# Two-layer modulated network: Strassen feed-forward blocks around an attention, LRU and Fourier mixer

A Trainium2 kernel in Tile, and a series of changes to it. Each change is traced through the code, then its result is given.

The kernel runs `DEPTH` = 2 layers, each with a feed-forward block, a mixer and a second feed-forward block, over 640 columns held as two halves of 320. Most fp32 weight products are made from a high and a low F32R part with three matmuls per step, and most gate and up products use a seven-product Strassen scheme whose column sums come from the generator `sums`. Weights arrive by DMA in five raw tags, are split by ScalarE and VectorE into arenas, and return tag and arena through `low` and `done`; short-lived halves rotate through `NTMP` = 4 tmp tiles. `slot` hands out a credit of time after many products to the queues `bg` and `bg2`, the generators and the modulation steps. Tile orders the engines from reads and writes in code order under `tc.manual_schedule()`, while the Python queues decide where in that order each piece of work is emitted.

## The inputs

The reference program's inputs, by name, type and shape:

~~~text
x_prompt: float32 [1, 128, 1024]
x_sample: float32 [1, 512, 1024]
c: float32 [1, 1024]
cache_k: float32 [1, 2, 128, 2, 64]
cache_v: float32 [1, 2, 128, 2, 64]
state_lru: float32 [1, 2, 2, 512]
c_ctx: float32 [1024]
w_ada: float32 [2, 1024, 9216]
b_ada: float32 [2, 9216]
norm_w: float32 [2, 3, 1024]
final_norm_w: float32 [1024]
ffn1_wg: float32 [2, 1024, 2816]
ffn1_wu: float32 [2, 1024, 2816]
ffn1_wd: float32 [2, 2816, 1024]
ffn2_wg: float32 [2, 1024, 2816]
ffn2_wu: float32 [2, 1024, 2816]
ffn2_wd: float32 [2, 2816, 1024]
w_in: float32 [2, 1024, 2304]
w_branch_gate: float32 [2, 1024, 3072]
b_branch_gate: float32 [2, 3072]
attn_sink: float32 [2, 8]
w_attn_out: float32 [2, 512, 1024]
conv_w: float32 [2, 4, 512]
conv_b: float32 [2, 512]
lru_wa: float32 [2, 2, 8, 64, 64]
lru_ba: float32 [2, 2, 512]
lru_wi: float32 [2, 2, 8, 64, 64]
lru_bi: float32 [2, 2, 512]
lru_lambda: float32 [2, 2, 512]
w_lru_out: float32 [2, 512, 1024]
w_fourier_out: float32 [2, 512, 1024]
w_o: float32 [2, 1024, 1024]
~~~

## The kernel

This version passes the check below. Parts that the changes do not touch are left out, as marked.

~~~python
from collections import deque
from itertools import chain
import numpy as np
import concourse.bacc as bacc
import concourse.bass as bass
import concourse.tile as tile
from concourse import mybir
from concourse.bass_utils import run_bass_kernel_spmd
F32 = mybir.dt.float32
F32R = mybir.dt.float32r
BF = mybir.dt.bfloat16
AF = mybir.ActivationFunctionType
OP = mybir.AluOpType
AX = mybir.AxisListType
D, DEPTH, SEQ, LS, T, HT = 1024, 2, 128, 512, 640, 320
NK = 8
THIRDS = [(0, 6), (6, 8), (14, 8)]
EPS = 1e-6
XW, CW = 648, 644
PIECES = {0: [(0, 128, 0), (128, 320, 1)], 1: [(320, 640, 1)]}
SEGS = ((0, 0, 128), (131, 128, 512))
_SM = {}
# ... lines 23 to 29 left out
    return n
NSM = _sm_layout()
ON_PE = ("PP", "PP", "PV", "PV", "PV", "PV", "PV", "PV")
CVD = 2
WARM = (20, 13, 1, 1, 8)
ON_POOL = (0, 4)
PUMPS = (2, 5)
AHEAD = 4
FILL = 32
NGATE = 2
NTMP = 4
LRU_AT = {"a": {0: 0, 4: 1}, "f": {2: 2, 5: 3}, "r": {}}
WA = [f"WA{i}" for i in range(8)]
MM = 0.147
PROD = 12 * MM
COST = {512: 0.65, 640: 0.78, 1024: 1.22, "sums": 1.3}
def classical(l, s):
    return 6 if (l, s) == (0, 0) else 4
def _plan():
    out = []
    c = lambda *key, w=1024: out.append(("c", key, w))
    for l in range(DEPTH):
        for s in (0, 2):
            if s == 2:
# ... lines 54 to 74 left out
                for d in range(8):
                    c(l, "wo", d)
            for f0, nf in THIRDS:
                n = classical(l, s) if f0 == 0 else 0
                for f in range(f0, f0 + n):
                    c(l, s, "g", f)
                    c(l, s, "u", f)
                for f in range(f0 + n, f0 + nf, 2):
                    out.append(("s", (l, s, "g", f), 1024))
                    out.append(("s", (l, s, "u", f), 1024))
                for d in range(8):
                    c(l, s, "d", f0, d, w=nf * 128)
    return out
PLAN = _plan()
second = lambda key: key[:3] + (key[3] + 1,)
LOADS = [x for kind, key, w in PLAN for x in ([(key, w)] if kind == "c" else [(key, w), (second(key), w)])]
STORED = [k for k, _ in LOADS if k[1] != "ft"]
WROW = {k: i for i, k in enumerate(STORED)}
NPE_ADA = 16
class Core:
    def __init__(self, tc, pools, io):
        self.tc, self.nc, self.io = tc, tc.nc, io
        self.sb, self.ps, self.dr = pools
        self.n_dma = self.n_split = self.n_done = self.step = 0
        self.raw, self.w, self.arena = {}, {}, {}
        self.free_arenas = []
        self.raw_free = [f"raw{i}" for i in range(5)]
        self.ada_max = 1
        self.ada_ready = []
        self.ntmp, self.odd = 0, None
        self.ring, self.nring = list(range(8)), 0
        self.ada = []
        self.later = None
        self.uid = 0
        self.paced, self.gen, self.t4, self.bg2 = False, None, None, deque()
        self.bg, self.credit = deque(), 0.0
    def t(self, tag, shape, dt=F32, name="t"):
        self.uid += 1
        return self.sb.tile(shape, dt, name=f"{name}_{self.uid}", tag=tag)
# ... lines 114 to 117 left out
    def tmp(self, w=HT):
        if self.odd is not None:
            t, self.odd = self.odd, None
            return t[:, HT:HT + w]
# ... lines 122 to 124 left out
    def pair(self, d):
        t = self.t(f"X{d // 2}", [128, 2, T], F32, "x")
        return [t[:, 0, :], t[:, 1, :]]
    def pump(self, n=99, loads=99):
        nc = self.nc
        while self.n_dma < len(LOADS) and loads:
            if len(self.raw_free) <= (max(0, self.ada_max - len(self.ada_ready)) if self.ada else 0):
                break
            loads -= 1
            key, w = LOADS[self.n_dma]
            tag = self.raw_free.pop(0)
            r = self.t(tag, [128, 1032], F32, "raw")
            self.raw[key] = (r, tag)
            src = self.io["ft"] if key[1] == "ft" else self.io["w"][WROW[key], :, :w]
            nc.sync.dma_start(r[:, :w], src)
            self.n_dma += 1
        self.steps(n)
# ... lines 142 to 165 left out
        def low():
            nc.vector.tensor_tensor(t[:, 1, :w], r[:, :w], t[:, 0, :w].bitcast(F32), op=OP.subtract)
            self.w[key] = t
            self.raw_free.append(tag)
            self.pump(0)
# ... lines 171 to 177 left out
    def operand(self, key):
# ... lines 179 to 184 left out
        L, R = slice(0, 512), slice(512, 1024)
        tt = nc.vector.tensor_tensor
        def split(name, src, w=1024, tag=None):
            if name == "e":
                a = next((a for a in ("WE0", "WE1") if a not in self.arena.values()), None)
                if a is None:
                    return False
                self.arena[key, name] = a
                t = self.t(a, [128, 2, 512], F32R, "w")
            else:
                t = self.arena_for(key, (key, name))
                if t is None:
                    return False
            nc.scalar.activation(t[:, 0, :w], src, AF.Copy)
            def low():
                tt(t[:, 1, :w], src, t[:, 0, :w].bitcast(F32), op=OP.subtract)
                self.w[key, name] = t
                if tag:
                    self.raw_free.append(tag)
            self.bg.append((COST[w], low))
            return True
# ... lines 206 to 233 left out
    def place(self, key):
# ... lines 235 to 244 left out
        if s == "q":
            free.sort(key=lambda a: a not in WA[4:7])
        elif s == 2:
            free.sort(key=lambda a: a in WA[:4])
        return free[0] if free else None
    def get(self, key):
        while key not in self.w:
            if self.bg and (key in self.arena or self.operand_blocked()):
                self.work()
                continue
            if self.later and key in self.arena:
                self.later.popleft()()
                continue
            n = self.n_done
            self.pump(1)
            assert self.n_done > n, (key, self.free_arenas, self.arena)
        return self.w[key]
    def work(self):
        c, f = self.bg.popleft()
        self.credit -= c
        f()
    def slot(self, cost, time=PROD, ada=0, early=0):
        self.paced = True
        self.credit = min(self.credit + time - cost, time)
        for _ in range(len(self.bg)):
            if self.credit < self.bg[0][0] / 2:
                break
            self.work()
        def mod(n):
            while n > 0 and self.credit > 0 and self.ada_ready:
                self.ada_step(1)
                self.credit -= 2 * COST[1024]
                n -= 1
        mod(early)
        while self.gen and self.credit > 0:
            if not next(self.gen):
                self.gen = None
            self.credit -= 1.35
        while len(self.bg) < 3:
            n = self.n_done
            s = self.n_split < len(PLAN) and PLAN[self.n_split][0] == "s" and self.step in (2, 3)
            if s and self.credit < COST["sums"] / 2:
                break
            self.pump(1)
            if self.n_done == n:
                break
            if s:
                self.credit -= COST["sums"]
        while self.t4 and self.credit > 0.4:
            if next(self.t4, None) is None:
                self.t4 = None
            self.credit -= 0.9
        while self.bg2 and self.credit > self.bg2[0][0] / 2:
            self.work2()
        mod(ada)
        self.paced = False
    def work2(self):
        c, f = self.bg2.popleft()
        self.credit -= c
        f()
    def flush(self):
        while self.gen and next(self.gen):
            pass
        self.gen = None
    def operand_blocked(self):
        if self.n_split == len(PLAN) or PLAN[self.n_split][0] == "c":
            return False
        key = PLAN[self.n_split][1]
        return self.step in (2, 3) and (key, "  ea"[self.step]) not in self.w
    def clear(self):
        while self.bg:
            self.work()
        while self.bg2:
            self.work2()
    def done(self, key):
        del self.w[key]
        a = self.arena.pop(key)
        if not a.startswith("WE"):
            self.free_arenas.append(a)
    def mm3(self, out, wt, c0, x, first, last):
        mm = self.nc.tensor.matmul
        wh, wl = wt[:, 0, c0:c0 + 128], wt[:, 1, c0:c0 + 128]
        mm(out, wh, x[0], start=first, stop=False)
        mm(out, wh, x[1], start=False, stop=False)
        mm(out, wl, x[0], start=False, stop=last)
    def banks(self, n):
        out = [self.ring[(self.nring + i) % len(self.ring)] for i in range(n)]
        self.nring = (self.nring + n) % len(self.ring)
        return out
    def use_banks(self, ring):
        if sorted(ring) != sorted(self.ring):
            self.ring, self.nring = list(ring), 0
    def gemm(self, key, n, rhs, half, c0=0, bank=None):
        wt = self.get(key)
        o = self.bank[self.banks(1)[0] if bank is None else bank][:, :HT]
        for k in range(n):
            hi, lo = rhs(k)
            s = slice(half * HT, half * HT + HT)
            self.mm3(o, wt, c0 + k * 128, (hi[:, s], lo[:, s]), k == 0, k == n - 1)
        return o
    def strassen(self, key, base, post):
        o = [self.bank[base + n][:, :HT] for n in range(4)]
        h0, h1 = slice(0, HT), slice(HT, 2 * HT)
        hs = lambda k, s: (self.hh[k][:, s], self.hl[k][:, s])
        b11, b21 = lambda j: hs(j, h0), lambda j: hs(j + 4, h0)
        b22, t4 = lambda j: hs(j + 4, h1), lambda j: hs(j, h1)
        t = lambda n: lambda j: self.T[n, j]
        prods = (("a", 0, b11, 0), ("b", 0, t(2), 1), ("c", 0, t(3), 2), ("c", 1, t(1), 3),
                 ("a", 1, b21, 0), ("e", 0, t4, 2), ("b", 1, b22, 3))
        for n, (part, c, x, b) in enumerate(prods):
            wt = self.get((key, part))
            if part == "e" and self.t4:
                for _ in self.t4:
                    pass
                self.t4 = None
            for j in range(4):
                c0 = c * 512 + j * 128
                wh, wl = wt[:, 0, c0:c0 + 128], wt[:, 1, c0:c0 + 128]
                xh, xl = x(j)
                for i, (w, v) in enumerate(((wh, xh), (wh, xl), (wl, xh))):
                    self.nc.tensor.matmul(o[b], w, v, start=n < 4 and j + i == 0, stop=j == 3 and i == 2,
                                          skip_group_check=True)
            if n in (3, 4, 5, 6):
                self.done((key, part))
            post[n](o)
    def hr(self, k):
        return self.hh[k], self.hl[k]
    def gemm_h(self, key, half, bank=None):
        return self.gemm(key, NK, self.hr, half, bank=bank)
    def mod(self, l, i, ty, cond, d):
        return self.mods[:, l, ty, cond, i * 8 + d:i * 8 + d + 1]
# ... lines 376 to 378 left out
    def queue_ada(self, l, i, types):
        for ty in types:
            for d in range(8):
                self.ada.append((l, i, ty, d))
    def ada_load(self):
        while self.ada and self.raw_free and len(self.ada_ready) < self.ada_max:
            l, i, ty, d = self.ada.pop(0)
            tag = self.raw_free.pop(0)
            r = self.t(tag, [128, 1032], F32, "ra")[:, :D]
            self.nc.sync.dma_start(r, self.io["ada"][l * 72 + (i * 3 + ty) * 8 + d])
            self.ada_ready.append((l, i, ty, d, r, tag))
    def ada_step(self, n):
        for _ in range(n):
            self.ada_load()
            if not self.ada_ready:
                return
            l, i, ty, d, r, tag = self.ada_ready.pop(0)
            for c in range(2):
                self.nc.vector.scalar_tensor_tensor(
                    self.junk, r, 1.0, self.rows[:, c, :], op0=OP.mult, op1=OP.mult,
                    accum_out=self.mods[:, l, ty, c, i * 8 + d:i * 8 + d + 1])
            self.raw_free.append(tag)
            if d == 7:
                self.fin_ada(l, i, ty, 0, 8)
            self.ada_load()
    def ada_until(self, l, i, ty):
        while any(a[:3] == (l, i, ty) for a in self.ada) or any(a[:3] == (l, i, ty) for a in self.ada_ready):
            self.ada_step(1)
    def fin_ada(self, l, i, ty, d0, n):
        nc = self.nc
# ... lines 409 to 418 left out
    def stats(self, d, half):
# ... lines 420 to 423 left out
        else:
            q = self.tmp()
            nc.scalar.activation(q, self.x[d][:, s], AF.Square)
            nc.vector.tensor_tensor(self.acc[half], self.acc[half], q, op=OP.add)
    def accsplit(self, half):
        nc = self.nc
        t = self.tmp2(F32R)
        self.ahi, self.alo = t[:, :HT], t[:, HT:]
        nc.scalar.activation(self.ahi, self.acc[half], AF.Copy)
        nc.vector.tensor_tensor(self.alo, self.acc[half], self.ahi.bitcast(F32), op=OP.subtract)
    def ones_mm(self):
        mm = self.nc.tensor.matmul
        o = self.bank[self.banks(1)[0]][:, :HT]
        mm(o, self.ones, self.ahi, start=True, stop=False)
        mm(o, self.ones, self.alo, start=False, stop=True)
        return o
    def post(self, *sums):
        nc = self.nc
        ms, r0, r1, r2 = ([self.tmp() for _ in sums] for _ in range(4))
        each = [(j, half, o) for j, (half, o) in enumerate(sums)]
        for j, half, o in each:
            nc.vector.tensor_scalar(ms[j], o, 1.0 / D, EPS, op0=OP.mult, op1=OP.add)
        for j, half, o in each:
            nc.scalar.activation(r0[j], o, AF.Abs_reciprocal_sqrt, scale=1.0 / D, bias=self.eps)
        for j, half, o in each:
            nc.vector.tensor_tensor(r1[j], r0[j], r0[j], op=OP.mult)
        for j, half, o in each:
            nc.vector.scalar_tensor_tensor(r2[j], r1[j], -0.5, ms[j], op0=OP.mult, op1=OP.mult)
        for j, half, o in each:
            nc.vector.scalar_tensor_tensor(self.rstd[half], r2[j], 1.5, r0[j], op0=OP.add, op1=OP.mult)
    def hmake(self, l, i, half, ks, pumps=(), low1=None):
        nc = self.nc
        for ty in (0, 1):
            self.ada_until(l, i, ty)
        todo = [(k, h) for k in ks for h in ((half,) if half in (0, 1) else half)]
        hx = {}
        sl = lambda h: slice(h * HT, h * HT + HT)
        def pre(j):
            k, half = todo[j]
            hx[j] = self.tmp()
            nc.gpsimd.tensor_tensor(hx[j], self.x[k][:, sl(half)], self.rstd[half], op=OP.mult)
        def high(j):
            k, half = todo[j]
            h = hx[j]
            for a, b, c in PIECES[half]:
                p = h[:, a - half * HT:b - half * HT]
                if c == 0:
                    nc.scalar.activation(p, p, AF.Identity, bias=self.mod(l, i, 0, c, k), scale=self.mod(l, i, 1, c, k))
                else:
                    nc.vector.tensor_scalar(p, p, self.mod(l, i, 1, c, k), self.mod(l, i, 0, c, k),
                                            op0=OP.mult, op1=OP.add)
            nc.scalar.activation(self.hh[k][:, sl(half)], h, AF.Copy)
        def low(j):
            k, half = todo[j]
            e = low1 if low1 and half else nc.vector
            e.tensor_tensor(self.hl[k][:, sl(half)], hx[j], self.hh[k][:, sl(half)].bitcast(F32), op=OP.subtract)
        n = len(todo)
        for j in range(min(n, 3)):
            pre(j)
        for j in range(n + 1):
            if j < n:
                high(j)
                if j + 3 < n:
                    pre(j + 3)
            if j:
                low(j - 1)
                while self.later:
                    self.later.popleft()()
                if j - 1 in pumps:
                    self.later = deque()
                    self.pump(1)
        self.later = None
    def yout(self, half, ks):
        nc = self.nc
        for k in ks:
            y = self.tmp()
            s = slice(half * HT, half * HT + HT)
# ... lines 501 to 503 left out
    def xadd(self, l, i, d, half, o):
        nc = self.nc
        for a, b, c in PIECES[half]:
            nc.vector.scalar_tensor_tensor(self.x[d][:, a:b], o[:, a - half * HT:b - half * HT],
                                           self.mod(l, i, 2, c, d), self.x[d][:, a:b], op0=OP.mult, op1=OP.add)
    def tail(self, l, i, key, n, rhs, ahead):
        nc = self.nc
        self.ada_until(l, i, 2)
        nxt = (l, i + 1) if i < 2 else (l + 1, 0)
        fin = nxt[0] == DEPTH
        if not fin:
            for ty in (0, 1):
                self.ada_until(*nxt, ty)
        def prod(d, half):
            o = self.gemm(key(d), n, rhs, half)
            if half == 1:
                self.done(key(d))
            return o
        def evac(d, half, o):
            self.xadd(l, i, d, half, o)
            self.stats(d, half)
        def unit(d, half):
            evac(d, half, prod(d, half))
        def h(half, ks):
            if fin:
                self.yout(half, ks)
            else:
                self.hmake(nxt[0], nxt[1], half, ks, PUMPS)
        nc.scalar.activation(self.warm, self.one1, AF.Abs_reciprocal_sqrt)
        for d in range(ahead):
            unit(d, 0)
            self.pump(1)
        for d in range(8 - ahead):
            unit(d, 1)
            self.pump(1)
            unit(d + ahead, 0)
        self.accsplit(0)
        last = [(8 - ahead, prod(8 - ahead, 1))]
        self.post((0, self.ones_mm()))
        for d in range(9 - ahead, 8):
            last.append((d, prod(d, 1)))
        h(0, range(8))
        if fin:
            self.finish(l, i, last)
            return
        for d, o in last:
            evac(d, 1, o)
        self.accsplit(1)
        self.pump(2)
    def finish(self, l, i, last):
        nc = self.nc
        mm = nc.tensor.matmul
        s = slice(HT, 2 * HT)
        x = [t[:, s] for t in self.x]
        qs = []
        def square(d):
            qs.append(self.tmp())
            nc.scalar.activation(qs[-1], x[d], AF.Square)
        def scale(d):
            nc.scalar.activation(x[d], x[d], AF.Copy, scale=self.small("fnw", d))
        add = lambda: nc.vector.tensor_tensor(self.acc[1], self.acc[1], qs.pop(0), op=OP.add)
        for d in range(8 - len(last)):
            scale(d)
        for n, (d, o) in enumerate(last):
            if d == 7:
                add()
            self.xadd(l, i, d, 1, o)
            if d == 7:
                self.accsplit(1)
            square(d)
            if 0 < n and d < 7:
                add()
        o = self.bank[self.banks(1)[0]][:, :HT]
        mm(o, self.ones, self.ahi, start=True, stop=False)
        mm(o, self.ones, self.alo, start=False, stop=False)
        mm(o, self.ones.bitcast(F32), qs[0], start=False, stop=True)
        self.post((1, o))
        for d in range(8 - len(last), 8):
            scale(d)
        for d in range(8):
            y = self.tmp()
            e = nc.gpsimd if d in ON_POOL else nc.vector
            e.tensor_tensor(y, x[d], self.rstd[1], op=OP.mult)
            (nc.scalar if d in ON_POOL else nc.sync).dma_start(self.io["y"][d, :, s], y)
# ... lines 588 to 614 left out
        def low(k):
            nc.vector.tensor_tensor(self.hl[k][:, s], self.xf[k], self.hh[k][:, s].bitcast(F32), op=OP.subtract)
# ... lines 617 to 624 left out
    def sums(self, again):
        nc = self.nc
        tt = nc.vector.tensor_tensor
        f = lambda x: x.bitcast(F32)
        h0, h1 = slice(0, HT), slice(HT, 2 * HT)
        if again:
            self.whole()
            for k in (0, 4, 1, 5, 2, 6, 3, 7):
                tt(self.xf[k], f(self.hh[k][:, h1]), f(self.hl[k][:, h1]), op=OP.add)
                if k >= 4:
                    yield True
        assert all(a in self.free_arenas for a in WA[4:])
        tiles = []
        for a in WA[4:]:
            self.free_arenas.remove(a)
            tiles.append(self.t(a, [128, 3, 2, HT], F32R, "T"))
        self.T = {}
        for n, (t, j) in enumerate((t, j) for t in (2, 3, 1) for j in range(4)):
            x = tiles[n // 3][:, n % 3]
            self.T[t, j] = x[:, 0, :], x[:, 1, :]
        def split(dst, src):
            nc.scalar.activation(dst[0], src, AF.Copy)
            return lambda: tt(dst[1], src, f(dst[0]), op=OP.subtract)
        lows = []
        for j in range(4):
            x12, x22 = self.xf[j], self.xf[j + 4]
            t1 = self.tmp()
            tt(t1, x12, f(self.hh[j][:, h0]), op=OP.subtract)
            tt(t1, t1, f(self.hl[j][:, h0]), op=OP.subtract)
            new = [split(self.T[1, j], t1)]
            yield True
            tt(x12, x22, x12, op=OP.subtract)
            new.append(split(self.T[3, j], x12))
            tt(x22, x22, t1, op=OP.subtract)
            new.append(split(self.T[2, j], x22))
            yield True
            for z in lows:
                z()
            lows = new
            yield True
        for z in lows:
            z()
        yield True
        for j in range(4):
            x22 = self.xf[j + 4]
            tt(x22, f(self.hh[j + 4][:, h0]), x22, op=OP.subtract)
            tt(x22, x22, f(self.hl[j + 4][:, h0]), op=OP.add)
            yield True
        yield False
        lows = []
        for j in range(4):
            dst = self.hh[j][:, h1], self.hl[j][:, h1]
            new = split(dst, self.xf[j + 4])
            for z in lows:
                z()
            lows = [new]
            yield True
        lows[0]()
    def ffn(self, l, i, first=None):
        nc = self.nc
        hid = {}
        def hidden(f):
            r = f - f0
            if r not in hid:
                hid[r] = self.t(f"RA{r}", [128, 2, XW], F32R, "hid")
            return hid[r]
        def evac(f, half, og, ou, pump=1):
            h = hidden(f)
            s = slice(half * HT, half * HT + HT)
            sg, hd = self.tmp(), self.tmp()
            nc.scalar.activation(sg, og, AF.Silu)
            nc.vector.tensor_tensor(hd, ou, sg, op=OP.mult)
            nc.scalar.activation(h[:, 0, s], hd, AF.Copy)
            low = lambda: nc.vector.tensor_tensor(h[:, 1, s], hd, h[:, 0, s].bitcast(F32), op=OP.subtract)
            if pump is None:
                self.bg.appendleft((0.47, low))
                return
            self.pump(pump)
            low()
        def unit(f, half, pump=1):
            og = self.gemm_h((l, i, "g", f), half)
            ou = self.gemm_h((l, i, "u", f), half)
# ... lines 707 to 710 left out
        def pair(f):
            tt = nc.vector.tensor_tensor
            lo, hi = slice(0, HT), slice(HT, 2 * HT)
            gate, up = [], []
            side = self.slot
            def finish(n):
                tt(up[n], up[n], gate[n], op=OP.mult)
                h = hidden(f + n)
                nc.scalar.activation(h[:, 0, :T], up[n], AF.Copy)
                self.bg2.append((COST[T], lambda: tt(h[:, 1, :T], up[n], h[:, 0, :T].bitcast(F32), op=OP.subtract)))
            def posts(x, isup):
                U, V = x[0][:, hi], x[1][:, hi]
                def p0(o):
                    nc.scalar.activation(U, o[0], AF.Copy)
                    side(0.0)
                def p1(o):
                    tt(U, U, o[1], op=OP.add)
                    side(0.47)
                def p2(o):
                    tt(V, U, o[2], op=OP.add)
                    side(0.47)
                def p3(o):
                    tt(V, V, o[3], op=OP.add)
                    side(0.47)
                def p4(o):
                    nc.scalar.activation(x[0][:, lo], o[0], AF.Copy if isup else AF.Silu)
                    side(0.0)
                def p5(o):
                    tt(x[1][:, lo], U, o[2], op=OP.add)
                    if isup:
                        finish(1)
                    else:
                        nc.scalar.activation(x[1], x[1], AF.Silu)
                    side(0.47 + COST[T] * isup)
                def p6(o):
                    tt(U, U, o[3], op=OP.add)
                    if isup:
                        finish(0)
                    else:
                        nc.scalar.activation(U, U, AF.Silu)
                    side(0.47 + COST[T] * isup)
                return p0, p1, p2, p3, p4, p5, p6
            for n, (a, x) in enumerate((("g", gate), ("u", up))):
                while n and self.bg2:
                    self.work2()
                x += self.tmp2(), self.tmp2()
                self.strassen((l, i, a, f), 4 * n, posts(x, n))
        self.use_banks(range(8))
        for f0, nf in THIRDS:
            hid.clear()
            n = classical(l, i) if f0 == 0 else 0
            if f0 == 0:
                keys = [(l, i, a, f) for f in (0, 1) for a in "gu"]
                if first:
# ... lines 765 to 770 left out
                    for k in keys:
                        self.done(k)
                    self.pump(2)
                    sums = self.sums(True)
                    for f in range(2, n):
                        if f == 3:
                            self.gen = sums
                        for half in range(2):
                            unit(f, half, None)
                            self.slot(0.5, 6 * NK * MM, 1, 1)
                else:
                    os = self.group(keys[:2], 0)
                    self.pump(1)
                    evac(0, 0, os[0], os[1], pump=0)
                    nc.scalar.activation(self.warm, self.one1, AF.Abs_reciprocal_sqrt)
                    self.second_half(l, i)
                    unit(1, 0, pump=1)
                    os = self.group(keys[:2], 1)
                    self.pump(1)
                    sums = self.gen = self.sums(False)
                    evac(0, 1, os[0], os[1], None)
                    self.slot(1.0, 6 * NK * MM)
                    unit(1, 1, None)
                    self.slot(0.5, 6 * NK * MM)
                    for f in range(2, n):
                        for half in range(2):
                            unit(f, half, None)
                            self.slot(0.5, 6 * NK * MM)
                if n < nf:
                    self.flush()
                    self.t4 = sums
            for f in range(f0 + n, f0 + nf, 2):
                pair(f)
            self.clear()
            if f0 == THIRDS[-1][0]:
                self.free_arenas += WA[4:]
            self.use_banks(range(8))
            rhs = lambda k: (hid[k][:, 0, :T], hid[k][:, 1, :T])
            key = lambda d: (l, i, "d", f0, d)
            if f0 == THIRDS[-1][0]:
                self.tail(l, i, key, nf, rhs, AHEAD)
                return
            self.ada_until(l, i, 2)
            self.ada_max = 2
            if f0 and first:
                self.bg.extend((0.2, lambda f=f: f()) for f in self.softplus())
            for d in range(8):
                for half in range(2):
                    o = self.gemm(key(d), nf, rhs, half)
                    if half == 1:
                        self.done(key(d))
                    self.xadd(l, i, d, half, o)
                    if d == 7 and half == 1:
                        self.ada_max = 1
                    self.slot(0.65 if half == 0 else 0.5, 3 * nf * MM, 1)
            if n == nf:
                self.flush()
                self.t4 = sums
    def mixer(self, l):
        nc, tc = self.nc, self.tc
        bank = self.bank
        mm = nc.tensor.matmul
        half_s = lambda h: slice(h * HT, h * HT + HT)
        qraw = [self.t(f"RA{4 + t // 2}", [128, 2, XW], F32, "qraw") for t in (0, 2)]
# ... lines 835 to 837 left out
        if "WA7" in self.free_arenas:
            self.free_arenas.remove("WA7")
        assert "WA7" not in self.arena.values()
        kraw = self.t("WA7", [128, 2064], F32, "kraw")
        vraw = kvr[:, :T]
# ... lines 843 to 851 left out
        def take():
            a = next(a for a in WA[4:7] if a in self.free_arenas)
            self.free_arenas.remove(a)
            return a
# ... lines 856 to 884 left out
        for half in range(2):
# ... lines 886 to 900 left out
            for t in ("v", 1, 2, 3):
# ... lines 902 to 913 left out
                if half == 0 and t == 1:
                    self.norm1(l, 1)
                    spill = [self.dr.tile([128, T], F32, name=f"spill{l}_{d}") for d in range(8)]
# ... lines 917 to 921 left out
        V = self.t(take(), [128, 2064], F32, "vx")[:, :768].rearrange("p (a b) -> p a b", a=6)
# ... lines 923 to 956 left out
            def cubic():
                nc.vector.scalar_tensor_tensor(a, a, 1.0, y, op0=OP.add, op1=OP.mult)
# ... lines 959 to 999 left out
        def fill(n):
            for _ in range(n):
                if next(fil, self) is self:
                    return
# ... lines 1004 to 1016 left out
        LOW, UPP = self.masks[:, 0:128], self.masks[:, 128:256]
# ... lines 1018 to 1026 left out
        def s1(pair):
            n = units[pair[0]][0]
            qc, kc, kv, masks = blocks[n]
            N = 128 * len(kv)
# ... lines 1031 to 1054 left out
            nc.scalar.activation(e, e, AF.Exp)
        def sums(pair):
            n, h = units[pair[0]]
            e, z = (sm[:, n % 2, i, h:h + 5:4] for i in (3, 2))
            nc.vector.tensor_tensor(e, e, z, op=OP.add)
            nc.vector.reciprocal(e, e)
        def norm(pair):
            for u in pair:
                n, h = units[u]
                w = pt_[:, u % 4, :128 * len(blocks[n][2])]
                nc.scalar.activation(w, w, AF.Copy, scale=sm[:, n % 2, 3, h:h + 1])
        def slot(u):
            return slots[(u // 4 * 2 + u % 2) % 4], slice(u // 2 % 2 * 128, u // 2 % 2 * 128 + 128)
        def s2(u):
            kv = blocks[units[u][0]][2]
            N = 128 * len(kv)
# ... lines 1071 to 1076 left out
        def s3(u):
            n, h = units[u]
            kv = blocks[n][2]
            for c, v in enumerate(kv):
                for g in range(2):
                    mm(bank[6 + n % 2][64 * g:64 * g + 64, h * 128:h * 128 + 256], V[:, v, 64 * g:64 * g + 64],
                       slot(u + g)[0][:, c, :], start=c == 0, stop=c == len(kv) - 1)
        def s4(n):
            qc = blocks[n][0]
# ... lines 1086 to 1091 left out
        NU = len(units)
        for u in range(0, NU + 8, 2):
# ... lines 1094 to 1105 left out
            fill(2)
            for _ in range(3):
                if later:
                    later.popleft()()
            if u < NU:
                sums((u, u + 1))
            fill(2)
        fill(10 ** 6)
        while later:
            later.popleft()()
        self.later = None
        self.use_banks((0, 1, 2, 3))
        self.free_arenas.append("WA7")
        mr = {}
        merged = {}
        def lru(j):
            L = [self.t(f"WA{4 + a}", [128, 3, CW], F32, "lru") for a in range(2)]
            L = [x[:, b, :] for x in L for b in range(3)]
            XH = self.t("WA6", [128, 2, CW], F32R, "xh")
            xc = xg[j][:, 0, :CW]
            nc.scalar.activation(XH[:, 0, :], xc, AF.Copy)
            nc.vector.tensor_tensor(XH[:, 1, :], xc, XH[:, 0, :].bitcast(F32), op=OP.subtract)
            yield
            yield
            key = (l, "lw", j)
            wt = self.get(key)
            hv = []
            for dr in range(2):
                bias = l * 8 + dr * 4 + j
                for gate in range(2):
                    for half in range(2):
                        o = bank[4 + 2 * gate + half][:, :CW // 2]
                        s = slice(half * (CW // 2), (half + 1) * (CW // 2))
                        self.mm3(o, wt, (dr * 2 + gate) * 128, (XH[:, 0, s], XH[:, 1, s]), True, True)
                        nc.scalar.activation(L[gate][:, s], o, AF.Sigmoid,
                                             bias=self.small("bi" if gate else "ba", bias))
# ... lines 1142 to 1155 left out
                for n, (pc, t0, ln) in enumerate(SEGS):
                    A, B, H = a[:, pc:pc + ln], u[:, pc:pc + ln], hd[:, pc:pc + ln]
                    if dr:
                        A, B, H = A[:, ::-1], B[:, ::-1], H[:, ::-1]
# ... lines 1160 to 1176 left out
        def merge_out(d):
# ... lines 1178 to 1187 left out
            return merged[d]
        def step():
            while side:
                if next(side[0], self) is self:
# ... lines 1192 to 1194 left out
        def drain():
            while side:
                step()
# ... lines 1198 to 1259 left out
        CC, SC, CP, SP_, ALT = fc[:, 0:128], fc[:, 128:256], fc[:, 256:384], fc[:, 384:512], fc[:, 512:770]
# ... lines 1261 to 1265 left out
        def fold(g, half, o):
            X = xfr[g % 2]
            nc.scalar.activation(X[:, half_s(half)], o, AF.Copy)
            if half == 1:
                E, O = eo[g % 2][:, :256], eo[g % 2][:, 256:]
# ... lines 1271 to 1275 left out
        def four1(g):
            X = xfr[g % 2]
            E, O = eo[g % 2][:, :256], eo[g % 2][:, 256:]
# ... lines 1279 to 1290 left out
        def four2(g):
            ft = self.get((l, "ft", 0))
            Th, Tl = f5[:, g % 2, 0, :], f5[:, g % 2, 1, :]
            P, Q, R = bank[6][:, 0:258], bank[7][:, 0:258], bank[6][:, 384:512]
# ... lines 1295 to 1340 left out
    def start(self):
        nc, io = self.nc, self.io
        S = self.sb
        self.sm = S.tile([128, NSM], F32, name="small")
        nc.sync.dma_start(self.sm, io["small"])
        self.hh = [S.tile([128, T], F32R, name=f"hh{k}") for k in range(8)]
        self.hl = [S.tile([128, T], F32R, name=f"hl{k}") for k in range(8)]
        self.bank = [self.ps.tile([128, 512], F32, name=f"bank{i}") for i in range(8)]
        acc = S.tile([128, T], F32, name="acc")
        self.acc = [acc[:, :HT], acc[:, HT:]]
        self.rstd = [S.tile([128, HT], F32, name=f"rstd{i}") for i in range(2)]
        self.mods = S.tile([128, DEPTH, 3, 2, 24], F32, name="mods")
        self.sto = S.tile([128, DEPTH * 8], F32, name="sto")
        self.att = S.tile([128, 2, 4, 8], F32, name="att")
        self.ident = S.tile([128, 128], F32, name="ident")
        self.identb = S.tile([128, 128], BF, name="identb")
        self.masks = S.tile([128, 256], BF, name="masks")
        self.ones = S.tile([128, 128], F32R, name="ones")
        self.nsink = S.tile([128, DEPTH * 8], F32, name="nsink")
        self.hgb = S.tile([128, DEPTH * 24], F32, name="hgb")
        self.csp = S.tile([128, 3, DEPTH * 8], F32, name="csp")
        self.one1 = S.tile([128, 1], F32, name="one1")
        self.warm = S.tile([128, 1], F32, name="warm")
        nc.vector.memset(self.one1, 1.0)
        self.eps = S.tile([128, 1], F32, name='eps')
        nc.vector.memset(self.eps, EPS)
        self.wk = S.tile([128, 6, DEPTH * 8], F32, name="wk")
        sc = S.tile([128, 8, 2], F32, name="sc")
        self.junk = acc.bitcast(BF)[:, :D]
        j32 = S.tile([128, 128], F32, name="one")
# ... lines 1371 to 1395 left out
        load(3)
        def warm(n, alone=True):
            for _ in range(n):
                mm(bank[6][:, :256], self.masks[:, :128], self.masks, start=alone, stop=alone)
# ... lines 1400 to 1405 left out
        self.rows = S.tile([128, 2, D], F32, name="rows")
# ... lines 1407 to 1452 left out
        def first(keys):
# ... lines 1454 to 1463 left out
            for k in range(NK):
                side = ada_pe(k + 2) if k + 2 < NK else iter(())
                prods = [(half, n) for half in range(2) for n in range(4) if half == 0 or n < 3]
                for p in ((0, 1), (2,)) if k == 0 else ((0, 1, 2),):
                    for half, n in sorted(prods, key=lambda z: z[1]) if k == 0 else prods[:3] + prods[4:] + prods[3:4]:
# ... lines 1469 to 1473 left out
                        if k == 0 and p[0] or k and half:
                            for _ in range(3):
                                next(side, None)
                for _ in side:
                    pass
                if k == 0:
                    warm(WARM[4], False)
                if k + 1 < NK:
                    self.hmake(0, 0, (0, 1), [k + 1], low1=nc.gpsimd)
                if k + 2 < NK:
                    ada(k + 2)
# ... lines 1485 to 1493 left out
            nc.gpsimd.affine_select(m[:, 0:128], z, pattern=[[1, 128]], compare_op=OP.is_ge, fill=-8e30,
                                    base=0, channel_multiplier=-1)
            nc.gpsimd.affine_select(m[:, 128:256], z, pattern=[[-1, 128]], compare_op=OP.is_ge, fill=-8e30,
                                    base=0, channel_multiplier=1)
            nc.gpsimd.tensor_copy(self.identb, self.ident)
            nc.gpsimd.tensor_copy(self.masks, m)
            self.ada_load()
            return [b[:, :HT] for b in bank[:7]]
        self.queue_ada(0, 0, (2,))
        for i in (1, 2):
            self.queue_ada(0, i, (0, 1, 2))
        for i in range(3):
            self.queue_ada(1, i, (0, 1, 2))
        return first
    def softplus(self):
        nc = self.nc
        todo = []
        class Later:
            def __init__(self, e):
                self.e = e
            def __getattr__(self, name):
                return lambda *a, **k: todo.append(lambda: getattr(self.e, name)(*a, **k))
        v, act = Later(nc.vector), Later(nc.scalar)
        wk = self.wk
        lam = self.small("lam", 0, DEPTH * 8)
        u, e, d, s, s2, p = (wk[:, i, :] for i in range(6))
        v.scalar_tensor_tensor(u, lam, -1.0, lam, op0=OP.mult, op1=OP.max)
        act.activation(e, u, AF.Tanh, scale=1.0 / 32)
        v.tensor_scalar(d, e, 1.0, None, op0=OP.add)
        v.reciprocal(d, d)
        v.tensor_scalar(e, e, -1.0, 1.0, op0=OP.mult, op1=OP.add)
        v.tensor_tensor(e, e, d, op=OP.mult)
        for _ in range(4):
            v.tensor_tensor(e, e, e, op=OP.mult)
        v.tensor_scalar(d, e, 2.0, None, op0=OP.add)
        v.reciprocal(d, d)
        v.tensor_tensor(s, e, d, op=OP.mult)
        v.tensor_tensor(s2, s, s, op=OP.mult)
        v.tensor_scalar(p, s2, 1.0 / 19, None, op0=OP.mult)
        for k in range(8, 0, -1):
            v.scalar_tensor_tensor(p, p, 1.0 / (2 * k + 1), s2, op0=OP.add, op1=OP.mult)
        v.scalar_tensor_tensor(p, p, 1.0, s, op0=OP.add, op1=OP.mult)
        v.tensor_scalar(d, lam, -1.0, 0.0, op0=OP.mult, op1=OP.max)
        v.tensor_scalar(d, d, 4.0, None, op0=OP.mult)
        v.scalar_tensor_tensor(s, p, 8.0, d, op0=OP.mult, op1=OP.add)
        for i, c in enumerate((-2.0, -4.0, 2.0)):
            v.tensor_scalar(self.csp[:, i, :], s, c, None, op0=OP.mult)
        return todo
# ... lines 1542 to 1550 left out
def tables():
# ... lines 1552 to 1558 left out
    C = cos[ax, :, j]
    S = sin[ax, :, j] * np.where(hi, 1.0, -1.0)[:, None].astype(np.float32)
# ... lines 1561 to 1570 left out
def prepare(inputs):
# ... lines 1572 to 1580 left out
    W = np.zeros((len(STORED), 128, 1024), np.float32)
# ... lines 1582 to 1630 left out
    def put(name, v):
        sm[:, _SM[name]:_SM[name] + v.shape[1]] = v
# ... lines 1633 to 1649 left out
OUTS = {"y": (8, 128, T), "nk": (DEPTH, 128, 128), "nv": (DEPTH, 128, 128), "st": (128, DEPTH * 8)}
def build(tc, **io):
    with tc.tile_pool(name="sb", bufs=1) as sb, \
            tc.tile_pool(name="ps", bufs=1, space=bass.MemoryType.PSUM) as ps, \
            tc.tile_pool(name="dr", bufs=1, space=bass.MemoryType.DRAM) as dr, tc.manual_schedule():
        Core(tc, (sb, ps, dr), io).run()
def finish(r):
    y = r["y"].reshape(D, T).T
    nk = r["nk"].reshape(DEPTH, 2, 64, SEQ).transpose(0, 3, 1, 2)[None]
    nv = r["nv"].reshape(DEPTH, 2, 64, SEQ).transpose(0, 3, 1, 2)[None]
    st = r["st"].reshape(128, DEPTH, 2, 4).transpose(1, 2, 3, 0).reshape(1, DEPTH, 2, 512)
    f = np.ascontiguousarray
    return f(y[None, :SEQ]), f(y[None, SEQ:]), f(nk), f(nv), f(st)
def kernel(**inputs):
    nc = bacc.Bacc("TRN2", target_bir_lowering=False, num_devices=1, dynamic_dma_scratch_size=1024)
    arrays = prepare(inputs)
    io = {n: nc.dram_tensor(n, a.shape, F32, kind="ExternalInput").ap() for n, a in arrays.items()}
    for n, s in OUTS.items():
        io[n] = nc.dram_tensor(n, s, F32, kind="ExternalOutput").ap()
# ... lines 1669 to 1673 left out
~~~

## The check

Each version is built for the chip and then run in the instruction-level simulator with its race detector on. The run must end, and the outputs must be finite and agree with the reference within bounds. A version can fail by a data race (a PSUM bank conflict among them), a semaphore race, a deadlock, NaN or inf, wrong values, a read of memory that it has not written, or a refusal by the build. The simulator fills memory that was never written with NaN and refuses most reads of bytes that still belong to an earlier tile. Tile gives a tile its slot at its first write; tiles of one tag take their slots in the order in which the code first writes them, while other ready work may be reordered; a deadlock over slots is found when the kernel is built.

## Change 1, to the kernel above

~~~diff
--- before.py
+++ after.py
@@ -33,7 +33,8 @@
 CVD = 2
 WARM = (20, 13, 1, 1, 8)
 ON_POOL = (0, 4)
-PUMPS = (2, 5)
+LAST_AT = 1
+PUMPS = (4, 6)
 AHEAD = 4
 FILL = 32
 NGATE = 2
@@ -100,7 +101,7 @@
         self.free_arenas = []
         self.raw_free = [f"raw{i}" for i in range(5)]
         self.ada_max = 1
-        self.ada_ready = []
+        self.ada_ready, self.ada_slot, self.nslot = [], [], 0
         self.ntmp, self.odd = 0, None
         self.ring, self.nring = list(range(8)), 0
         self.ada = []
@@ -276,24 +277,28 @@
                 self.credit -= 2 * COST[1024]
                 n -= 1
         mod(early)
-        while self.gen and self.credit > 0:
-            if not next(self.gen):
-                self.gen = None
-            self.credit -= 1.35
-        while len(self.bg) < 3:
-            n = self.n_done
-            s = self.n_split < len(PLAN) and PLAN[self.n_split][0] == "s" and self.step in (2, 3)
-            if s and self.credit < COST["sums"] / 2:
-                break
-            self.pump(1)
-            if self.n_done == n:
-                break
-            if s:
-                self.credit -= COST["sums"]
+        more = True
+        while more:
+            more = False
+            if self.gen and self.credit > 0:
+                more = next(self.gen)
+                if not more:
+                    self.gen = None
+                self.credit -= 1.35
+            if len(self.bg) < 3:
+                n = self.n_done
+                s = self.n_split < len(PLAN) and PLAN[self.n_split][0] == "s" and self.step in (2, 3)
+                if s and self.credit < COST["sums"] / 2:
+                    continue
+                self.pump(1)
+                if self.n_done > n:
+                    more = True
+                    if s:
+                        self.credit -= COST["sums"]
         while self.t4 and self.credit > 0.4:
             if next(self.t4, None) is None:
                 self.t4 = None
-            self.credit -= 0.9
+            self.credit -= 1.35
         while self.bg2 and self.credit > self.bg2[0][0] / 2:
             self.work2()
         mod(ada)
@@ -334,13 +339,15 @@
     def use_banks(self, ring):
         if sorted(ring) != sorted(self.ring):
             self.ring, self.nring = list(ring), 0
-    def gemm(self, key, n, rhs, half, c0=0, bank=None):
+    def gemm(self, key, n, rhs, half, c0=0, bank=None, stop=True, more=None):
         wt = self.get(key)
-        o = self.bank[self.banks(1)[0] if bank is None else bank][:, :HT]
-        for k in range(n):
+        o = more
+        if more is None:
+            o = self.bank[self.banks(1)[0] if bank is None else bank][:, :HT]
+        for k in range(n) if more is None else (n - 2, n - 1):
             hi, lo = rhs(k)
             s = slice(half * HT, half * HT + HT)
-            self.mm3(o, wt, c0 + k * 128, (hi[:, s], lo[:, s]), k == 0, k == n - 1)
+            self.mm3(o, wt, c0 + k * 128, (hi[:, s], lo[:, s]), k == 0, stop and k == n - 1)
         return o
     def strassen(self, key, base, post):
         o = [self.bank[base + n][:, :HT] for n in range(4)]
@@ -451,7 +458,7 @@
             nc.vector.scalar_tensor_tensor(r2[j], r1[j], -0.5, ms[j], op0=OP.mult, op1=OP.mult)
         for j, half, o in each:
             nc.vector.scalar_tensor_tensor(self.rstd[half], r2[j], 1.5, r0[j], op0=OP.add, op1=OP.mult)
-    def hmake(self, l, i, half, ks, pumps=(), low1=None):
+    def hmake(self, l, i, half, ks, pumps=(), low1=None, at={}):
         nc = self.nc
         for ty in (0, 1):
             self.ada_until(l, i, ty)
@@ -489,6 +496,8 @@
                 low(j - 1)
                 while self.later:
                     self.later.popleft()()
+                for f in at.get(j - 1, ()):
+                    f()
                 if j - 1 in pumps:
                     self.later = deque()
                     self.pump(1)
@@ -542,12 +551,15 @@
         self.post((0, self.ones_mm()))
         for d in range(9 - ahead, 8):
             last.append((d, prod(d, 1)))
-        h(0, range(8))
         if fin:
+            h(0, range(8))
             self.finish(l, i, last)
             return
-        for d, o in last:
-            evac(d, 1, o)
+        n = len(last)
+        at = {}
+        for j, (d, o) in enumerate(last):
+            at.setdefault(min(6, LAST_AT + 4 - n + j), []).append(lambda d=d, o=o: evac(d, 1, o))
+        self.hmake(nxt[0], nxt[1], 0, range(8), PUMPS, at=at)
         self.accsplit(1)
         self.pump(2)
     def finish(self, l, i, last):
@@ -665,14 +677,12 @@
         for z in lows:
             z()
         yield True
+        yield False
+        lows = []
         for j in range(4):
             x22 = self.xf[j + 4]
             tt(x22, f(self.hh[j + 4][:, h0]), x22, op=OP.subtract)
             tt(x22, x22, f(self.hl[j + 4][:, h0]), op=OP.add)
-            yield True
-        yield False
-        lows = []
-        for j in range(4):
             dst = self.hh[j][:, h1], self.hl[j][:, h1]
             new = split(dst, self.xf[j + 4])
             for z in lows:
@@ -814,9 +824,10 @@
             self.ada_max = 2
             if f0 and first:
                 self.bg.extend((0.2, lambda f=f: f()) for f in self.softplus())
+            lead = [self.gemm(key(0), nf - 2, rhs, half, stop=False) for half in range(2)]
             for d in range(8):
                 for half in range(2):
-                    o = self.gemm(key(d), nf, rhs, half)
+                    o = self.gemm(key(d), nf, rhs, half, more=lead.pop(0) if lead else None)
                     if half == 1:
                         self.done(key(d))
                     self.xadd(l, i, d, half, o)
~~~

It interleaves `sums` steps with pumping in `slot`, delays the `xf[j + 4]` updates past `yield False`, starts the first down products early through `more`, and evacuates the tail's last products inside `hmake`. Two things are to be checked: whether every `hx` half keeps its tmp slot until `low` has read it, and whether `hh[j][:, h1]` and `hl[j][:, h1]` are complete before part "e" reads them.

With `AHEAD = 4`, `last` has four entries, and `min(6, LAST_AT + 4 - n + j)` gives the keys 1 to 4. `hmake` and the queued `stats` then take halves in this order: hx 0 to 5, q of d = 4, hx 6, q of 5, hx 7, q of 6, q of 7, places 0 to 11. Four tiles of two halves mean that the slot of place p is rewritten no sooner than place p + 7. hx 0 meets place 7 at j = 3, after `low(0)` at j = 1. hx 1 and hx 2 meet places 8 and 9 one trip after their `low`. hx 3 and hx 4 meet places 10 and 11 in the trip of their own `low(j - 1)`, which stands before the `at` loop. hx 5 meets only `accsplit(1)`, behind `hmake`.

`flush` stops at `yield False`, when every older reader of `xf[j + 4]` in `lows` has been called. Four resumptions write the four high halves, each after the first emitting the previous low, and the fifth runs `lows[0]()`. `for _ in self.t4` exhausts them between `get` and the part "e" matmuls; `slot` clears `self.t4` only at the generator's end.

Verdict: it passes the check.

Result: the version passed the check.

## Change 2, on top of change 1

~~~diff
--- before.py
+++ after.py
@@ -266,13 +266,14 @@
         f()
     def slot(self, cost, time=PROD, ada=0, early=0):
         self.paced = True
+        self.nslot += 1
         self.credit = min(self.credit + time - cost, time)
         for _ in range(len(self.bg)):
             if self.credit < self.bg[0][0] / 2:
                 break
             self.work()
         def mod(n):
-            while n > 0 and self.credit > 0 and self.ada_ready:
+            while n > 0 and self.credit > 0 and self.ada_ready and self.ada_slot[0] + 1 < self.nslot:
                 self.ada_step(1)
                 self.credit -= 2 * COST[1024]
                 n -= 1
@@ -394,12 +395,14 @@
             r = self.t(tag, [128, 1032], F32, "ra")[:, :D]
             self.nc.sync.dma_start(r, self.io["ada"][l * 72 + (i * 3 + ty) * 8 + d])
             self.ada_ready.append((l, i, ty, d, r, tag))
+            self.ada_slot.append(self.nslot)
     def ada_step(self, n):
         for _ in range(n):
             self.ada_load()
             if not self.ada_ready:
                 return
             l, i, ty, d, r, tag = self.ada_ready.pop(0)
+            self.ada_slot.pop(0)
             for c in range(2):
                 self.nc.vector.scalar_tensor_tensor(
                     self.junk, r, 1.0, self.rows[:, c, :], op0=OP.mult, op1=OP.mult,
@@ -823,17 +826,17 @@
             self.ada_until(l, i, 2)
             self.ada_max = 2
             if f0 and first:
-                self.bg.extend((0.2, lambda f=f: f()) for f in self.softplus())
-            lead = [self.gemm(key(0), nf - 2, rhs, half, stop=False) for half in range(2)]
+                self.bg2.extend((0.2, lambda f=f: f()) for f in self.softplus())
+            lead = [self.gemm(key(d), nf - 2, rhs, half, stop=False) for d in range(2) for half in range(2)]
             for d in range(8):
                 for half in range(2):
                     o = self.gemm(key(d), nf, rhs, half, more=lead.pop(0) if lead else None)
                     if half == 1:
                         self.done(key(d))
                     self.xadd(l, i, d, half, o)
-                    if d == 7 and half == 1:
+                    if d == 5:
                         self.ada_max = 1
-                    self.slot(0.65 if half == 0 else 0.5, 3 * nf * MM, 1)
+                    self.slot(0.65 if half == 0 else 0.5, 3 * nf * MM, int(d < 7))
             if n == nf:
                 self.flush()
                 self.t4 = sums
@@ -1120,6 +1123,8 @@
                     later.popleft()()
             if u < NU:
                 sums((u, u + 1))
+            if u % 4 == 2:
+                self.ada_step(1)
             fill(2)
         fill(10 ** 6)
         while later:
@@ -1508,6 +1513,7 @@
                                     base=0, channel_multiplier=1)
             nc.gpsimd.tensor_copy(self.identb, self.ident)
             nc.gpsimd.tensor_copy(self.masks, m)
+            self.ada_max = 2
             self.ada_load()
             return [b[:, :HT] for b in bank[:7]]
         self.queue_ada(0, 0, (2,))
~~~

It delays `ada_step` by slots, adds steps in the attention loop, raises `ada_max` earlier, moves `softplus` to `bg2`, and leads with four partial down products. Two things are to be checked: whether `junk`, which shares bytes with `acc`, is written only while `acc` holds no live sum, and whether `get` always finds a raw tag and an arena for the weights held at once.

`junk` is the first 1024 bf16 of `acc`, 512 of its 640 fp32 columns, and `ada_step` writes it. After `start`, `acc` is filled in `tail`, by `stats` and by `add` in `finish`, and last read by `accsplit`. `tail` makes its `ada_until` calls before its first unit, and those in `hmake` then find nothing left for `nxt`. `tail` calls no `slot`. The `slot` calls in `ffn` and the new `ada_step(1)` in the attention loop all lie outside the span from a tail's first `stats` to its `accsplit(1)`, so no live sum is overwritten.

`ada_slot` is appended and popped with `ada_ready`, so `ada_slot[0]` always belongs to the first entry. Of five raw tags `ada_load` holds at most 2, and `pump` reserves only `max(0, self.ada_max - len(self.ada_ready))`; weights can always hold 3, and a Strassen operand needs 2. Each weight's tag comes back in `low`, which `get` can reach through `work`. The T tiles occupy `WA[4:]`, leaving four arena names. The four partial products need `key(0)` and `key(1)`, two arenas, and the parts of any pairs before them were released by `strassen` at n = 3 to 6.

Verdict: it passes the check.

Result: the version passed the check.

## Change 3, on top of change 2

~~~diff
--- before.py
+++ after.py
@@ -526,8 +526,12 @@
         if not fin:
             for ty in (0, 1):
                 self.ada_until(*nxt, ty)
+        lead = {}
+        if i != 1:
+            for d in range(3):
+                lead[d, 0] = self.gemm(key(d), n - 2, rhs, 0, stop=False)
         def prod(d, half):
-            o = self.gemm(key(d), n, rhs, half)
+            o = self.gemm(key(d), n, rhs, half, more=lead.get((d, half)))
             if half == 1:
                 self.done(key(d))
             return o
~~~

It makes `tail` issue the first `n - 2` steps of three half-0 products before its first unit, except when `i` is 1. Two things are to be checked: whether no other product takes a `lead` bank between its partial sum and its continuation, and whether three weights can be resident together given the arenas and the raw tags that `ada_ready` holds.

`use_banks(range(8))` leaves a ring of eight before `tail`, and the four partial products of each earlier third were all popped by d = 1 of their loop. The new `lead` takes banks b, b+1 and b+2. After it come the `warm` activation and the units (0,0), (1,0) and (2,0), whose `gemm` gets `more` and so skips `banks`; `xadd` reads each result before its unit ends. The next taker is (3,0) with b+3, and b returns only for (2,1), five takes after that. No product touches a `lead` bank early.

`prod` releases a key only at half 1, so `for d in range(ahead)` already kept `key(0)` to `key(3)` together; three resident weights lie within those four. `ffn` has put `WA[4:]` back in `free_arenas` by then. `ada_ready` never holds more than 2 of the five raw tags, and `ada_max` is 1 again since `d == 5`, so at least 3 tags serve weights. A resident weight holds none, because `low` returns its tag when the split is complete.

Verdict: it passes the check.

Result: the version passed the check.

## Change 4, on top of change 1

~~~diff
--- before.py
+++ after.py
@@ -101,7 +101,7 @@
         self.free_arenas = []
         self.raw_free = [f"raw{i}" for i in range(5)]
         self.ada_max = 1
-        self.ada_ready, self.ada_slot, self.nslot = [], [], 0
+        self.ada_ready = []
         self.ntmp, self.odd = 0, None
         self.ring, self.nring = list(range(8)), 0
         self.ada = []
@@ -523,8 +523,12 @@
         if not fin:
             for ty in (0, 1):
                 self.ada_until(*nxt, ty)
+        lead = {}
+        if i != 1:
+            for d in range(3):
+                lead[d, 0] = self.gemm(key(d), n - 2, rhs, 0, stop=False)
         def prod(d, half):
-            o = self.gemm(key(d), n, rhs, half)
+            o = self.gemm(key(d), n, rhs, half, more=lead.get((d, half)))
             if half == 1:
                 self.done(key(d))
             return o
~~~

It drops the `ada_slot` and `nslot` fields and makes `tail` start three half-0 products early, with two contraction steps left for `more`. Two things are to be checked: whether the continued `gemm` covers each of the `n` steps once with `start` only on the first, and whether `get` can hold the first three keys' weights before `done` returns any arena.

In `ffn`'s `tail`, n is 8. `lead[d, 0]` calls `gemm` with `n - 2` = 6 and `stop=False`, which runs k = 0 to 5; the continuation runs `(n - 2, n - 1)`, that is 6 and 7. Together they make 8 steps of three matmuls, none repeated, from the same weight columns `c0 + k * 128`. `start` is true only for `k == 0` in the first call, and `stop` only for k = 7 in the second. Each of the three products has its own bank of the ring, so the clearing by another product's first matmul, which the Trainium skill ("PSUM — Partial Sum Buffer") limits to one bank, cannot reach it. Six steps stay in place and two are added.

`prod` calls `done(key(d))` only when half is 1. The loop `for d in range(ahead)` holds `key(0)` to `key(3)` with `AHEAD = 4`, and `lead` needs the first three of them. `self.free_arenas += WA[4:]` precedes `tail`, and raw tags return in `low`. The removed fields `ada_slot` and `nslot` stand in `__init__` alone, so nothing reads them.

Verdict: it passes the check.

Result: the version passed the check.

## Change 5, on top of change 1

~~~diff
--- before.py
+++ after.py
@@ -101,7 +101,7 @@
         self.free_arenas = []
         self.raw_free = [f"raw{i}" for i in range(5)]
         self.ada_max = 1
-        self.ada_ready, self.ada_slot, self.nslot = [], [], 0
+        self.ada_ready = []
         self.ntmp, self.odd = 0, None
         self.ring, self.nring = list(range(8)), 0
         self.ada = []
@@ -559,8 +559,8 @@
         at = {}
         for j, (d, o) in enumerate(last):
             at.setdefault(min(6, LAST_AT + 4 - n + j), []).append(lambda d=d, o=o: evac(d, 1, o))
+        at[max(at)].append(lambda: self.accsplit(1))
         self.hmake(nxt[0], nxt[1], 0, range(8), PUMPS, at=at)
-        self.accsplit(1)
         self.pump(2)
     def finish(self, l, i, last):
         nc = self.nc
~~~

It drops the `ada_slot` and `nslot` fields and runs `accsplit(1)` inside `hmake`, after the last queued `evac`, instead of after `hmake`. Two things are to be checked: whether `acc[1]` includes all eight `stats` contributions when `accsplit(1)` reads it, and whether the tile that `tmp2` takes there holds no `hx` half that a later `low` still reads.

`stats` for half 1 runs in `unit(d, 1)` for d = 0 to 3 and in the queued `evac` calls for d = 4 to 7. `at` has the keys 1 to 4, and the append puts `accsplit(1)` behind `evac` of d = 7 under key 4. `acc[1]` has all eight contributions.

That list runs at j = 5, after `low(4)`; `low(5)` is emitted at j = 6. By then 12 halves are out: hx 0 to 5, q, hx 6, q, hx 7, q, q. If hx 0 opens a tile, hx 5 lies in the third, six tiles are full, and `tmp2` takes the seventh. If hx 0 fills a left-over half, hx 5 opens a tile and three more follow. Either way, with `NTMP = 4`, `tmp2` comes to the slot of hx 5.

ScalarE's write of `self.ahi` waits for that single slot. The slot is held until `low(5)` reads hx 5. `low(5)` sits on VectorE behind the subtraction into `self.alo`, which waits for `self.ahi`. The circle is closed, and later raw loads, whose tags wait for readers queued behind it on VectorE, stall too.

Verdict: it deadlocks.

Result: the version deadlocked.

~~~text
DeadlockException: Deadlock detected!
Tile raw_333_4657 (needed by I-4658, InstDMACopy from kernel.py::140) is waiting for a slot of tag 'raw4' of pool 'sb' (bufs=1); all of that tag's slots are held by raw_312_4277.
Tile tmp_331_4647 (needed by I-4648, InstActivation from kernel.py::439) is waiting for a slot of tag 'tmp2' of pool 'sb' (bufs=1); all of that tag's slots are held by tmp_327_4610.
If the tiles on a line above must be live at the same time, raise bufs= for their tag or give some of them another tag.
  line 1680, in kernel: with tile.TileContext(nc) as tc:
~~~

## Change 6, to the kernel above

~~~diff
--- before.py
+++ after.py
@@ -314,8 +314,6 @@
     def clear(self):
         while self.bg:
             self.work()
-        while self.bg2:
-            self.work2()
     def done(self, key):
         del self.w[key]
         a = self.arena.pop(key)
@@ -353,10 +351,6 @@
                  ("a", 1, b21, 0), ("e", 0, t4, 2), ("b", 1, b22, 3))
         for n, (part, c, x, b) in enumerate(prods):
             wt = self.get((key, part))
-            if part == "e" and self.t4:
-                for _ in self.t4:
-                    pass
-                self.t4 = None
             for j in range(4):
                 c0 = c * 512 + j * 128
                 wh, wl = wt[:, 0, c0:c0 + 128], wt[:, 1, c0:c0 + 128]
~~~

It removes the `bg2` drain from `clear` and the `t4` drain that precedes the part "e" product in `strassen`. Two things are to be checked: whether every `t4` step is emitted before part "e" reads `hh[j][:, h1]` and `hl[j][:, h1]`, and whether the low halves `h[:, 1, :T]` queued by `finish` are written before the down products read `hid`.

After `yield False` five resumptions of `sums` remain. Only `slot` now makes them, while credit exceeds 0.4, and no line ties the part "e" product to their end. That order is lost, but it concerns values, and the build stops sooner.

`finish` queues in `bg2` a subtraction of cost 0.78 that reads `up[n]`. `p5` and `p6` each earn 1.764 - 1.25 = 0.514. `slot` serves `bg` first, where `pump` queues down weights of 1.22 as `done` frees arenas at n = 3 and 4. From the cap of 1.764 at `p4`, one leaves 0.544, the next in `p5` -0.162, and `p6` reaches 0.352, under the 0.39 needed. The subtraction reading `up[0]` survives `clear`, and the down products are emitted before its low half is written.

`tail` calls no `slot`. `gate` and `up` fill the four tmp slots, so the third new tile of `stats` wants that of `up[0]`. ScalarE's `AF.Square` waits for it; VectorE waits for q at the add into `acc`; the subtraction that would release `up[0]` is emitted behind that add. Raw loads whose tags wait for readers that follow on VectorE stall too.

Verdict: it deadlocks.

Result: the version deadlocked.

~~~text
DeadlockException: Deadlock detected!
Tile raw_314_4332 (needed by I-4333, InstDMACopy from kernel.py::139) is waiting for a slot of tag 'raw1' of pool 'sb' (bufs=1); all of that tag's slots are held by raw_303_4144.
Tile tmp_312_4326 (needed by I-4327, InstActivation from kernel.py::420) is waiting for a slot of tag 'tmp2' of pool 'sb' (bufs=1); all of that tag's slots are held by tmp_291_3996.
If the tiles on a line above must be live at the same time, raise bufs= for their tag or give some of them another tag.
  line 1663, in kernel: with tile.TileContext(nc) as tc:
~~~
